# A change to a kernel

A Trainium2 kernel in Tile. Each change is traced through the code before it is run; then its result is given, and at the end why.

## The inputs

From the reference program:

~~~python
D_MODEL = 1024
BATCH = 1
SEQ = 512
DEPTH = 2
N_META = 16
D_ATTN = 512
D_REC = 512
D_MIX = D_ATTN + D_REC
ATTN_HEADS = 4
ATTN_HEAD_DIM = 64
V_HEAD_DIM = 2 * ATTN_HEAD_DIM
ROPE_DIM = ATTN_HEAD_DIM // 4
ROPE_THETA = 500000.0
REC_BLOCKS = 8
REC_BLOCK_DIM = D_REC // REC_BLOCKS
CONV_WIDTH = 4
LRU_C = 8.0
D_FF = -(-8 * D_MODEL // (3 * 256)) * 256
Q_BLOCK = 128
EPS = 1e-6
N_IN = 3 * D_ATTN + 2 * D_REC
CHUNK = 64
QBLOCK = 128
MIX_WIDTH = D_MODEL
HEAD_DIM = 64
CONV_WIDTH_2 = MIX_WIDTH // 4
CONV_K = 3
ATT_WIDTH = (MIX_WIDTH - CONV_WIDTH_2) // 2
DSA_HEADS = ATT_WIDTH // HEAD_DIM
CHK_HEADS = ATT_WIDTH // HEAD_DIM
ROPE_DIM_2 = HEAD_DIM // 4
IDX_HEADS = 8
IDX_DIM = 32
IDX_ROPE_DIM = IDX_DIM // 4
TOPK_MAX = 256
BAND_CHUNKS = 8
REL_CLIP = 128
REL_SIZE = (CHUNK - 1) + REL_CLIP + 1
MEM_LEN = 256
MEM_HEADS = 4
MEM_HEAD_DIM = D_MODEL // MEM_HEADS
D_FF_2 = 4 * D_MODEL
LN_EPS = 1e-5
ALPHA = (2.0 * DEPTH) ** 0.25
BETA = (8.0 * DEPTH) ** -0.25
def setup_inputs(seed=0):
    out = dict(first_inputs(seed))
    for name, value in second_inputs(seed + 1).items():
        if name != "x":
            out[name + "_2"] = value
    return out
def setup_inputs(seed=0):
    import zlib
    import numpy as np
    out = dict(_drawn_inputs(seed))
    spreads = {}
    factors = {'q_norm_g': 3.429, 'k_norm_g': 3.094, 'lambda_q2': 2.729, 'b_rg': 8.0, 'b_ig': 8.0}
    for name, (base, spread) in spreads.items():
        noise = np.random.default_rng([zlib.crc32(name.encode()), seed]).standard_normal(out[name].shape)
        drawn = base * np.exp(spread * noise) if base else spread * noise
        out[name] = __import__('jax').numpy.asarray(drawn.astype(out[name].dtype))
    for name, factor in factors.items():
        out[name] = (out[name] * factor).astype(out[name].dtype)
    return out
~~~

## The kernel

This version passes the check below. Parts that the changes do not touch are left out, as marked.

~~~python
import itertools
import math
from contextlib import ExitStack
import concourse.bass as bass
import concourse.tile as tile
from concourse import mybir
from concourse._compat import with_exitstack
F32 = mybir.dt.float32
F32R = mybir.dt.float32r
BF = mybir.dt.bfloat16
I32 = mybir.dt.int32
AF = mybir.ActivationFunctionType
OP = mybir.AluOpType
AX = mybir.AxisListType
D = 1024
S = 512
NM = 16
T = S + NM
FF1 = 2816
FF2 = 4096
SWAP = [i + 8 if i < 8 else i - 8 if i < 16 else i for i in range(32)]
G_MIX, G_FFN, QG, KG, SUB, CW, CB, BRG, BIG, LRU, RECG, LAM = 0, 8, 16, 17, 18, 19, 35, 39, 43, 47, 51, 55
N_PAR1 = 59
C_ID, C_BLK, C_MASK = 0, 128, 130
C_COS = C_MASK + 240
C_SIN = C_COS + T
C_INV = C_SIN + T
N_CST = C_INV + 4
LN_G, LN_B, CW2 = 0, 24, 48
N_PAR2 = 54
ALPHA = 4.0 ** 0.25
TWO_PI = (6.28125, float.fromhex("0x1.fb4p-10"), 2 * math.pi - 6.28125 - float.fromhex("0x1.fb4p-10"))
SWAP4 = [i + 4 if i < 4 else i - 4 if i < 8 else i for i in range(32)]
RSQRT = (0.7235756368277992, -0.8286977591370136, 0.7162484347877347, -0.6910104446405826)
LOW = -1e30
TAKEN = -3e38
@with_exitstack
def both_blocks(ctx: ExitStack, tc: tile.TileContext, xT, cst, par1, w1in, w1out, w1gu, w1dn, wgate,
                memT, pos, par2, rel, w2in, w2mix, w2mq, w2mkv, w2mo, w2f1, w2f2, out):
    nc = tc.nc
    consts = ctx.enter_context(tc.tile_pool(name="consts", bufs=1))
    wpool = ctx.enter_context(tc.tile_pool(name="w", bufs=1))
    res = ctx.enter_context(tc.tile_pool(name="res", bufs=1))
    psum = ctx.enter_context(tc.tile_pool(name="psum", bufs=1, space=bass.MemoryType.PSUM))
    BANKS = {"mm": 3, "sc": 2, "tr": 1, "av": 1, "bc": 1}
    EXTRA = {"mix1": None, "ff1": None, "mix2": "tr", "cross": "tr", "ff2": None}
    extra, turns = None, {}
    ALL = [(0, 264), (264, 528)]
    REAL = [(16, 528)]
    h = []
    for k in range(8):
        h.append(res.tile([128, T], F32, name=f"h{k}"))
    cs = consts.tile([128, C_COS], F32)
    ct = consts.tile([128, N_CST - C_COS], F32)
    xa = [(res.tile([128, T], F32R, name=f"xh{k}"), res.tile([128, T], F32R, name=f"xl{k}")) for k in range(8)]
    ident = cs[:, C_ID:C_ID + 128]
    blk = cs[:, C_BLK:C_BLK + 2]
    ones = consts.tile([128, 128], F32)
    nc.vector.memset(ones, 1.0 / D)
    one2 = consts.tile([128, 2], F32)
    nc.vector.memset(one2, 1.0)
    ident_b = consts.tile([128, 128], BF)
    mask_b = consts.tile([128, 240], BF)
    cos1, sin1 = ct[:, :T], ct[:, T:2 * T]
    inv = ct[:, 2 * T:]
    def f(ap):
        return ap.bitcast(F32)
    def weight(src, kt=8):
        raw = wpool.tile([128, 8, 128], F32, name="wraw", bufs=3)
        nc.sync.dma_start(raw[:, :kt], src)
        hi = wpool.tile([128, 8, 128], F32R, name="whi", bufs=3)
        nc.scalar.copy(hi[:, :kt], raw[:, :kt])
        lo = wpool.tile([128, 8, 128], F32R, name="wlo", bufs=3)
        nc.vector.tensor_sub(lo[:, :kt], raw[:, :kt], f(hi[:, :kt]))
        return hi, lo
    def mm3(ps, wh, wl, xh, xl, first, last):
        nc.tensor.matmul(ps, wh, xh, start=first, stop=False)
        nc.tensor.matmul(ps, wh, xl, start=False, stop=False)
        nc.tensor.matmul(ps, wl, xh, start=False, stop=last)
    def bank(name):
        n = turns[name] = turns.get(name, 0) + 1
        if name == extra and n % (BANKS[name] + 1) == 0:
            name = "bc"
        return psum.tile([128, 512], F32, name=name, bufs=BANKS[name])
    def share(part):
        nonlocal extra
        extra = EXTRA[part]
    def proj(w, xs, spans):
        got = []
        for a, b in spans:
            ps = bank("mm")
            for k, (xh, xl) in enumerate(xs):
                mm3(ps[:, :b - a], w[0][:, k], w[1][:, k], xh[:, a:b], xl[:, a:b], k == 0, k == len(xs) - 1)
            got.append((ps[:, :b - a], a, b))
        return got
    def split(hi, lo, x):
        nc.scalar.copy(hi, x)
        nc.vector.tensor_sub(lo, x, f(hi))
    def pieces(p, hi, lo, scale):
        nc.scalar.activation(hi, p, AF.Copy, scale=scale)
        nc.vector.scalar_tensor_tensor(lo, p, scale, f(hi), op0=OP.mult, op1=OP.subtract)
    def rsqrt(pool, v, rows, n):
        y = pool.tile([128, 16], F32, name="nwy", bufs=3)
        t = pool.tile([128, 16], F32, name="nwt", bufs=3)
        v, y, t = v[:rows, :n], y[:rows, :n], t[:rows, :n]
        nc.vector.tensor_scalar(y.bitcast(I32), v.bitcast(I32), -0.5, 1597463007.0, op0=OP.mult, op1=OP.add)
        u = pool.tile([128, 16], F32, name="nwu", bufs=3)[:rows, :n]
# ... lines 108 to 115 left out
    def rnorm(pool, xs, a, b, rhs, n, eps):
        c = rhs.shape[1]
        ch = 88 if (b - a) % 88 == 0 else 128
        J = (b - a) // ch
        ps = bank("av")
        for j in range(J):
            for e, x in enumerate(xs):
                nc.tensor.matmul(ps[:ch, 2 * j:2 * j + 2], x[:, a + ch * j:a + ch * j + ch], rhs[:, :2], start=e == 0,
                                 stop=e == len(xs) - 1)
        v = pool.tile([128, 16], F32, name="nwv", bufs=3)
        nc.vector.tensor_scalar(v[:ch, :2 * J], ps[:ch, :2 * J], 1.0 / n, eps, op0=OP.mult, op1=OP.add)
        y = rsqrt(pool, v, ch, 2 * J)
        got = []
        per = J if J * ch <= 512 else J // 2
        if rhs is blk:
            rep = pool.tile([128, 12, 64], F32, name="nrep", bufs=1)
            nc.scalar.copy(rep[:ch, :2 * J], y[:, :, None].to_broadcast([ch, 2 * J, 64]))
        for j0 in range(0, J, per):
            ps = bank("bc")
            for j in range(j0, j0 + per):
                src = rep[:ch, 2 * j:2 * j + 2].rearrange("p a b -> p (a b)") if rhs is blk else \
                    y[:, 2 * j:2 * j + 1].to_broadcast([ch, 128])
                nc.tensor.transpose(ps[:, ch * (j - j0):ch * (j - j0 + 1)], src, ident[:ch, :ch])
            got.append((ps[:, :ch * per], a + ch * j0, a + ch * (j0 + per)))
        return got
    def sumsq(pool, tiles, a, b):
        acc = pool.tile([128, T], F32, name="ss_acc", bufs=1)
        sq = pool.tile([128, T], F32, name="ss_sq", bufs=1)
        for i, t in enumerate(tiles):
            o = sq if i else acc
            nc.gpsimd.tensor_mul(o[:, a:b], t[:, a:b], t[:, a:b])
            if i:
                nc.gpsimd.tensor_add(acc[:, a:b], acc[:, a:b], sq[:, a:b])
        return [acc]
    WOUT = ((0, 1, 2, 3, 4, 5, 6, 7),)
    PAIRS, HEAD = 4, (4, 2, 3)
    TOPK = (1, 2, 3)
    STEPS2 = ('H', 'I', 'i1', 'i2', 'i3', 'Q1', 'Q0', 'Q2', 'C0', 'd0', 'A00', 'C1', 'A01', 'p', 'A10', 'A11', 'C2', 'v0', 'd2', 'v1', 'p', 'p', 'd3', 'A20', 'd1', 'A21')
    STEPS1 = ("q01", "a0", "q2", "a1", "g01", "q3", "a2", "g2", "a3", "g3")
    QROWS = [(0, 16)] + [(16 + 128 * i, 144 + 128 * i) for i in range(4)]
    KEYS = [128, 256, 384, 512, 528]
    for l in range(2):
        share("mix1")
        lam_init = 0.8 - 0.6 * math.exp(-0.3 * l)
        late = REAL if l == 1 else ALL
        l0 = late[0][0]
        with ExitStack() as lay:
            small = lay.enter_context(tc.tile_pool(name="small", bufs=1))
            par = small.tile([128, N_PAR1], F32)
            nc.sync.dma_start(par, par1[l])
            def col(c):
                return par[:, c:c + 1]
            def prep(gain, a, b):
                for k in range(8):
                    hi, lo = xa[k]
                    nc.scalar.activation(hi[:, a:b], h[k][:, a:b], AF.Copy, scale=col(gain + k))
                    nc.vector.scalar_tensor_tensor(lo[:, a:b], h[k][:, a:b], col(gain + k), f(hi[:, a:b]),
                                                   op0=OP.mult, op1=OP.subtract)
            w0 = None
            if l == 0:
                w0 = weight(w1in[l, 12])
                for k in range(8):
                    nc.sync.dma_start(h[k], xT[k])
                nc.sync.dma_start(cs, cst[:, :C_COS])
                nc.vector.tensor_copy(ident_b, ident)
                nc.vector.tensor_copy(mask_b, cs[:, C_MASK:])
            prep(G_MIX, 0, T)
            if l == 0:
                with tc.tile_pool(name="first", bufs=1) as fp:
                    acc = fp.tile([128, T], F32)
                    for k in range(8):
                        sq = fp.tile([128, T], F32, name="sq", bufs=3)
                        nc.scalar.activation(sq if k else acc, h[k], AF.Square)
                        if k:
                            nc.vector.tensor_add(acc, acc, sq)
                    rows = rnorm(small, [acc], 0, T, one2, D, 1e-6)
            else:
                rows = rnorm(small, sumsq(small, h, 0, T), 0, T, one2, D, 1e-6)
            rbc = small.tile([128, T], F32, name="rbc", bufs=1)
            for p, a, b in rows:
                nc.scalar.copy(rbc[:, a:b], p)
            lt = small.tile([128, 8], F32)
# ... lines 198 to 200 left out
            nc.tensor.matmul(ps[:, :2], ones, lt[:, 0:2], start=True, stop=True)
            nc.scalar.activation(lt[:, 2:4], ps[:, :2], AF.Exp, scale=float(D))
            nc.vector.tensor_sub(lt[:, 4:5], lt[:, 3:4], lt[:, 2:3])
            nc.vector.tensor_scalar(lt[:, 5:6], lt[:, 4:5], -lam_init, None, op0=OP.add)
            neglam = lt[:, 5:6]
            gs = small.tile([128, 10], F32)
# ... lines 207 to 209 left out
            lc = small.tile([128, 9, 4], F32)
            L = par[:, LRU:LRU + 4]
            nc.scalar.activation(lc[:, 0], L, AF.Abs)
            nc.scalar.activation(lc[:, 1], lc[:, 0], AF.Exp, scale=-1.0)
            nc.vector.tensor_scalar(lc[:, 2], lc[:, 1], 2.0, None, op0=OP.add)
            nc.vector.reciprocal(lc[:, 2], lc[:, 2])
# ... lines 216 to 226 left out
            with ExitStack() as mixer:
                actb = mixer.enter_context(tc.tile_pool(name="actb", bufs=1))
                at = mixer.enter_context(tc.tile_pool(name="at", bufs=1))
                with ExitStack() as recs:
                    rec = recs.enter_context(tc.tile_pool(name="rec", bufs=1, side="right"))
                    wg = wpool.tile([128, 8, 128], F32, name="wraw", bufs=3)
                    nc.sync.dma_start(wg, wgate[l])
                    wgh = rec.tile([128, 8, 128], F32R)
                    wgl = rec.tile([128, 8, 128], F32R)
# ... lines 236 to 239 left out
                    for i in range(4):
                        w = weight(w1in[l, 12 + i]) if i or w0 is None else w0
                        xr = rec.tile([128, T + 3], F32, name="xr", bufs=1)
                        nc.gpsimd.memset(xr[:, 0:3], 0.0)
                        for p, a, b in proj(w, xa, ALL):
                            nc.vector.tensor_mul(xr[:, 3 + a:3 + b], p, rbc[:, a:b])
                        xc = rec.tile([128, T], F32, name="xc", bufs=1)
                        nc.scalar.activation(xc, xr[:, 3:], AF.Identity, bias=col(CB + i), scale=col(CW + 12 + i))
                        for j in range(3):
                            nc.vector.scalar_tensor_tensor(xc, xr[:, j:j + T], col(CW + 4 * j + i), xc,
                                                           op0=OP.mult, op1=OP.add)
                        xch = rec.tile([128, T], F32R, name="xch", bufs=1)
                        xcl = rec.tile([128, T], F32R, name="xcl", bufs=1)
                        split(xch, xcl, xc)
                        rg = rec.tile([128, T], F32, name="rg", bufs=1)
                        ig = rec.tile([128, T], F32, name="ig", bufs=1)
                        for gi, g in enumerate((rg, ig)):
                            for a, b in ALL:
                                ps = bank("sc")
                                mm3(ps[:, :b - a], wgh[:, 4 * gi + i], wgl[:, 4 * gi + i], xch[:, a:b], xcl[:, a:b],
                                    True, True)
                                nc.scalar.activation(g[:, a:b], ps[:, :b - a], AF.Tanh, scale=0.5,
                                                     bias=gs[:, 2 + 4 * gi + i:3 + 4 * gi + i])
                        nc.vector.scalar_tensor_tensor(ig, ig, 1.0, xc, op0=OP.add, op1=OP.mult)
                        d = rec.tile([128, T], F32, name="d", bufs=1)
                        nc.scalar.activation(d, rg, AF.Tanh, scale=lc[:, 7, i:i + 1], bias=lc[:, 7, i:i + 1])
                        nc.scalar.activation(rg, rg, AF.Exp, scale=lc[:, 8, i:i + 1], bias=lc[:, 8, i:i + 1])
                        nc.vector.scalar_tensor_tensor(rg, rg, 1.0, d, op0=OP.add, op1=OP.mult)
                        nc.vector.scalar_tensor_tensor(d, rg, 2.0, rg, op0=OP.add, op1=OP.mult)
# ... lines 269 to 273 left out
                        hh = at.tile([128, T], F32, name=f"hh{i}", bufs=1)
# ... lines 275 to 277 left out
                odd = odds.enter_context(tc.tile_pool(name="odd", bufs=1, side="right"))
                heads, mix = {}, [None] * 8
                def qkv(hd):
                    pool = at if hd % 2 == 0 else odd
                    qs = pool.tile([128, 2, T], F32R, name="qs", bufs=1)
                    k1 = pool.tile([128, 2, T], F32R, name="k1", bufs=1)
                    k2 = pool.tile([128, 2, T], F32R, name="k2", bufs=1)
                    for m, gain, spans in ((4 + hd, col(KG), ALL), (hd, gs[:, 0:1], late)):
                        w = weight(w1in[l, m])
                        raw = at.tile([128, T], F32, name="raw", bufs=3)
                        sq = at.tile([128, T], F32, name="sq", bufs=1)
# ... lines 289 to 298 left out
                        hi = at.tile([128, T], F32R, name="nh", bufs=1)
                        lo = at.tile([128, T], F32R, name="nl", bufs=1)
                        split(hi[:, a0:b0], lo[:, a0:b0], raw[:, a0:b0])
                        for e in range(2):
                            r = slice(64 * e, 64 * e + 64)
                            if m < 4:
                                dst = ((qs, 0, hi), (qs, 64, lo))
                            else:
                                dst = ((k1, 0, hi), (k1, 64, hi), (k2, 0, lo), (k2, 64, lo))
                            for t, o, src in dst:
                                nc.sync.dma_start(f(t[o:o + 64, e, a0:b0]), f(src[r, a0:b0]))
                    w = weight(w1in[l, 8 + hd])
                    raw = at.tile([128, T], F32, name="raw", bufs=3)
                    for p, a, b in proj(w, xa, ALL):
                        nc.vector.tensor_mul(raw[:, a:b], p, rbc[:, a:b])
                    vh = pool.tile([128, 5, 128], F32R, name="vh", bufs=1)
                    vl = pool.tile([128, 5, 128], F32R, name="vl", bufs=1)
# ... lines 316 to 326 left out
                def attend1(hd):
                    qs, k1, k2, vh, vl = heads[hd]
                    oT = at.tile([128, T], F32, name="oT", bufs=1)
                    sq = at.tile([128, T], F32, name="osq", bufs=1)
                    for grp in range(2):
                        tiles = ((0, 1, 2) if l == 0 else (1, 2)) if grp == 0 else (3, 4)
                        g0, g1 = QROWS[tiles[0]][0], QROWS[tiles[-1]][1]
                        kts = tiles[-1] + 1
                        ath = at.tile([128, 5, 272], F32R, name="ath", bufs=1)
                        atl = at.tile([128, 5, 272], F32R, name="atl", bufs=1)
# ... lines 337 to 339 left out
                        for i in tiles:
                            q0, q1 = QROWS[i]
                            n = q1 - q0
                            nk = KEYS[i]
                            cut = [(0, max(nk, 256))] if nk <= 512 else [(0, 272), (272, nk)]
                            pr = []
                            st = at.tile([128, 12], F32, name="st", bufs=3)
                            for c in range(2):
                                p = at.tile([128, T], F32, name="p", bufs=3)
                                o = 6 * c
                                pss = []
                                for e, (a, b) in enumerate(cut):
# ... lines 352 to 357 left out
                                    nc.tensor.matmul(ps[:n, :b - a], qs[:, c, q0:q1], k2[:, c, a:b], start=False, stop=True)
                                    nc.vector.tensor_reduce(st[:n, o + e:o + e + 1], ps[:n, :min(b, q1) - a], axis=AX.X,
                                                            op=OP.max, negate=True)
                                    pss.append((ps, a, min(b, nk)))
                                mx = st[:n, o:o + 1]
                                if len(pss) == 2:
                                    mx = st[:n, o + 2:o + 3]
                                    nc.vector.tensor_tensor(mx, st[:n, o:o + 1], st[:n, o + 1:o + 2], OP.min)
                                for e, (ps, a, b) in enumerate(pss):
                                    nc.scalar.activation(p[:n, a:b], ps[:n, :b - a], AF.Exp, bias=mx,
                                                         accum_out=st[:n, o + 3 + e:o + 4 + e])
                                if len(pss) == 2:
                                    nc.vector.tensor_add(st[:n, o + 3:o + 4], st[:n, o + 3:o + 4], st[:n, o + 4:o + 5])
                                nc.vector.reciprocal(st[:n, o + 5:o + 6], st[:n, o + 3:o + 4])
                                pr.append(p)
                            nc.vector.tensor_scalar(st[:n, 11:12], st[:n, 11:12], neglam[:n], None, op0=OP.mult)
                            nc.scalar.activation(pr[1][:n, :nk], pr[1][:n, :nk], AF.Copy, scale=st[:n, 11:12])
                            nc.vector.scalar_tensor_tensor(pr[0][:n, :nk], pr[0][:n, :nk], st[:n, 5:6], pr[1][:n, :nk],
                                                           op0=OP.mult, op1=OP.add)
                            z = q0 - g0
                            full = nk // 128
                            ps = bank("tr")
                            for j in range(full):
                                nc.tensor.transpose(ps[:, 128 * j:128 * j + n], pr[0][:n, 128 * j:128 * j + 128], ident[:n, :n])
                            p3 = ps.rearrange("p (j c) -> p j c", j=4)[:, :full, :n]
                            split(ath[:, :full, z:z + n], atl[:, :full, z:z + n], p3)
                            if nk > 512:
                                ps = bank("tr")
                                nc.tensor.transpose(ps[:16, :n], pr[0][:n, 512:528], ident)
# ... lines 387 to 389 left out
                        for j in range(kts):
                            e = g - 256 if j else 0
                            mm3(ps[:, e:g], vh[:, j], vl[:, j], ath[:, j, e:g], atl[:, j, e:g], j == 0, j == kts - 1)
                        nc.vector.tensor_copy(oT[:, g0:g1], ps[:, :g])
# ... lines 394 to 396 left out
                    hi = actb.tile([128, T], F32R, name=f"bh{hd}")
                    lo = actb.tile([128, T], F32R, name=f"bl{hd}")
                    split(hi[:, l0:], lo[:, l0:], oT[:, l0:])
                    mix[hd] = hi, lo
                def gate(hd):
                    w = weight(w1in[l, 16 + hd])
                    gt = at.tile([128, T], F32, name="raw", bufs=3)
                    for p, a, b in proj(w, xa, late):
                        nc.vector.tensor_mul(gt[:, a:b], p, rbc[:, a:b])
                    nc.scalar.activation(gt[:, l0:], gt[:, l0:], AF.Gelu_apprx_tanh)
                    nc.vector.tensor_mul(hs[hd][:, l0:], hs[hd][:, l0:], gt[:, l0:])
                def recout():
                    rows = rnorm(small, sumsq(small, hs, l0, T), l0, T, one2, 512, 1e-6)
                    t2 = [at.tile([128, 2, T], F32R, name=n, bufs=1) for n in ("qs", "k1", "k2")]
                    t1 = [at.tile([128, 5, 128], F32R, name=n, bufs=1).rearrange("p a b -> p (a b)") for n in ("vh", "vl")]
                    spare = [t[:, e] for t in t2 for e in range(2)] + t1
                    for i in range(4):
                        for p, a, b in rows:
                            nc.vector.scalar_tensor_tensor(hs[i][:, a:b], hs[i][:, a:b], col(RECG + i), p, op0=OP.mult, op1=OP.mult)
                        hi, lo = spare[2 * i], spare[2 * i + 1]
                        split(hi[:, l0:T], lo[:, l0:T], hs[i][:, l0:])
                        mix[4 + i] = hi, lo
                def w_out(ks):
                    for m in range(8):
                        w = weight(w1out[l, m])
                        for a, b in late:
                            ps = bank("mm")
                            for k in ks:
                                mm3(ps[:, :b - a], w[0][:, k], w[1][:, k], mix[k][0][:, a:b], mix[k][1][:, a:b], k == ks[0],
                                    k == ks[-1])
                            nc.vector.tensor_add(h[m][:, a:b], h[m][:, a:b], ps[:, :b - a])
                for step in STEPS1:
                    for c in step[1:]:
                        {"q": qkv, "a": attend1, "g": gate}[step[0]](int(c))
                recout()
                for ks in WOUT:
                    w_out(ks)
                odds.close()
            with ExitStack() as ffn:
                share("ff1")
                ff = ffn.enter_context(tc.tile_pool(name="ff", bufs=1))
                prep(G_FFN, l0, T)
                r2 = small.tile([128, T], F32, name="rbc", bufs=1)
# ... lines 440 to 442 left out
                for nf in (8, 7, 7):
                    ys = []
                    for i in range(nf):
                        wg_ = weight(w1gu[l, 2 * (f0 + i)])
                        sg = ff.tile([128, T], F32, name="sg", bufs=3)
# ... lines 448 to 451 left out
                        su = ff.tile([128, T], F32, name="su", bufs=3)
# ... lines 453 to 455 left out
                        hi = ff.tile([128, T], F32R, name=f"yh{i}")
                        lo = ff.tile([128, T], F32R, name=f"yl{i}")
# ... lines 458 to 464 left out
    FULL = [(0, S)]
    HALF = [(0, 256), (256, 512)]
    QT = [(128 * i, 128 * i + 128) for i in range(4)]
    x2 = [(hi[:, :S], lo[:, :S]) for hi, lo in xa]
    def X(k, a, b):
        return h[k][:, NM + a:NM + b]
    def products(ms, spans, w, xs, evac, after=None):
        ws = {}
        for sp in spans:
            for m in ms:
                if m not in ws:
                    ws[m] = weight(w(m))
                for p, a, b in proj(ws[m], xs, [sp]):
                    evac(m, p, a, b)
            if after:
                after(*sp)
    def phase(nm, w, xs, evac, head=0, tail=0, after=None):
        products(range(head), HALF, w, xs, evac)
        for m in range(head, nm - tail):
            products([m], FULL, w, xs, evac)
        products(range(nm - tail, nm), HALF, w, xs, evac, after)
    with ExitStack() as blk2:
        sm = blk2.enter_context(tc.tile_pool(name="sm", bufs=1))
        tabs = []
        with tc.tile_pool(name="tab", bufs=1) as tb:
            halfpi = tb.tile([128, 1], F32)
            nc.vector.memset(halfpi, math.pi / 2)
            pi = tb.tile([128, S], I32)
            nc.sync.dma_start(pi, bass.AP(tensor=pos.tensor, offset=pos.offset, ap=[[0, 128], [1, S]]))
            pf = tb.tile([128, S], F32)
            nc.vector.tensor_copy(pf, pi)
            for n in range(2):
                ang = tb.tile([128, S], F32, name="ang")
                tn = tb.tile([128, S], F32, name="tn")
                if n:
                    co = sm.tile([128, S], F32, name="co")
                    si = sm.tile([128, S], F32, name="si")
                else:
                    co, si = cos1[:, :S], sin1[:, :S]
                nc.vector.tensor_scalar(ang, pf, inv[:, 2 * n:2 * n + 1], None, op0=OP.mult)
# ... lines 505 to 511 left out
                nc.scalar.activation(ang, ang, AF.Abs)
                nc.scalar.activation(co, ang, AF.Sin, bias=halfpi, scale=-1.0)
                tabs.append((co, si))
        def parts(pool, name, shape=None, **kw):
            return (pool.tile(shape or [128, S], F32R, name=name + "h", **kw),
                    pool.tile(shape or [128, S], F32R, name=name + "l", **kw))
        def rope(p, a, b, tab, swap):
            co, si = tab
            t = sm.tile([128, S], F32, name="rt", bufs=1)
            u = sm.tile([128, S], F32, name="ru", bufs=1)
            nc.vector.stream_shuffle(t[:, a:b], p, swap)
            nc.vector.tensor_mul(u[:, a:b], p, co[:, a:b])
            nc.gpsimd.tensor_mul(t[:, a:b], t[:, a:b], si[:, a:b])
            nc.vector.tensor_add(u[:, a:b], u[:, a:b], t[:, a:b])
            return u[:, a:b]
        class Norm:
            def __init__(self, pool, g, b, xs, store=False):
                self.pool, self.g, self.b, self.xs, self.store = pool, g, b, xs, store
                self.acc = pool.tile([128, S], F32, name="acc")
            def add(self, m, p, a, b, first=True, last=True):
                if first:
                    nc.vector.scalar_tensor_tensor(X(m, a, b), X(m, a, b), ALPHA, p, op0=OP.mult, op1=OP.add)
                else:
                    nc.vector.tensor_add(X(m, a, b), X(m, a, b), p)
                if last:
                    if m == 0:
                        nc.gpsimd.tensor_copy(self.acc[:, a:b], X(m, a, b))
                    else:
                        nc.gpsimd.tensor_add(self.acc[:, a:b], self.acc[:, a:b], X(m, a, b))
            def finish(self, a, b):
# ... lines 542 to 545 left out
                for k in range(8):
                    nc.vector.tensor_sub(X(k, a, b), X(k, a, b), mu)
                    sq = self.pool.tile([128, 256], F32, name=f"nsq{k}")
                    nc.scalar.activation(sq, X(k, a, b), AF.Square)
                    if k % 2 and k < 2 * PAIRS:
                        nc.gpsimd.tensor_add(sq, sq, pairs.pop())
                    pairs.append(sq)
# ... lines 553 to 568 left out
        for l in range(2):
            par = sm.tile([128, N_PAR2], F32, name="par2", bufs=2)
# ... lines 571 to 573 left out
            mixp = keep.enter_context(tc.tile_pool(name="mixp", bufs=1, side="right"))
            mixb = parts(mixp, "mb", [128, 6, S])
            mix = [None, None] + [(mixb[0][:, k], mixb[1][:, k]) for k in range(6)]
            with ExitStack() as mixer:
                mx = mixer.enter_context(tc.tile_pool(name="mx", bufs=1))
                dq = mx.tile([128, 6, S], F32R, name="dq")
                dk = parts(mx, "dk")
                dvv = parts(mx, "dvv", [128, 4, 128])
                iw = mx.tile([128, 4, 8], F32, name="iw")
                sc = [mx.tile([128, QT[i][1]], F32, name=f"isc{i}") for i in range(4)]
                nc.gpsimd.memset(sc[0][:, :128], 0.0)
                nc.gpsimd.memset(sc[0][:64, 64:128], LOW)
                idxs = ExitStack()
                idx = idxs.enter_context(tc.tile_pool(name="idx", bufs=1, side="right"))
                iq = idx.tile([128, 8, S], F32R, name="iq")
                ik = idx.tile([128, S], F32R, name="ik")
                nat, chk, ch = {}, {}, None
                def win(m):
                    return w2in[l, m]
                def natural():
                    return parts(mx, "n", bufs=1)
                def transposed(raw, n):
                    ps = bank("tr")
                    for j in range(4):
                        nc.tensor.transpose(ps[:, 128 * j:128 * j + n], raw[:n, QT[j][0]:QT[j][1]], ident[:n, :n])
                    return ps.rearrange("p (j c) -> p j c", j=4)
                def attend(ps, nk, bias, dst):
                    st = mx.tile([128, 4], F32, name="st", bufs=4)
                    p = mx.tile([128, S + 2], F32, name="p", bufs=2)
                    nc.vector.tensor_tensor_reduce(p[:, :nk], ps[:, :nk], bias, scale=-1.0, scalar=3.4e38, op0=OP.add,
                                                   op1=OP.min, accum_out=st[:, 0:1])
                    nc.scalar.activation(p[:, :nk], p[:, :nk], AF.Exp, bias=st[:, 0:1], scale=-1.0, accum_out=st[:, 1:2])
                    nc.vector.reciprocal(st[:, 2:3], st[:, 1:2])
                    nc.scalar.activation(p[:, :nk], p[:, :nk], AF.Copy, scale=st[:, 2:3])
                    turn(p, nk, dst)
                def turn(p, nk, dst):
                    ps = bank("tr")
                    for j in range(nk // 128):
                        nc.tensor.transpose(ps[:, 128 * j:128 * j + 128], p[:, 128 * j:128 * j + 128], ident)
                    split(dst[0], dst[1], ps[:, :nk].rearrange("p (j c) -> p j c", c=128))
                def scores(q, k1, k2, n):
                    ps = bank("sc")
                    n = max(n, 256)
                    nc.tensor.matmul(ps[:, :n], q, k1[:, :n], start=True, stop=False)
                    nc.tensor.matmul(ps[:, :n], q, k2[:, :n], start=False, stop=True)
                    return ps
                def index_in(m, p, a, b):
                    hi, lo = natural()
                    split(hi, lo, rope(p, a, b, tabs[1], SWAP4))
                    for e in range(4):
                        for o, t in ((0, hi), (32, lo), (64, hi), (96, lo)):
                            nc.sync.dma_start(f(iq[o:o + 32, 4 * m + e]), f(t[32 * e:32 * e + 32]))
                def head_in(m, p, a, b):
                    if m == 2:
                        u = rope(p, a, b, tabs[1], SWAP4)
                        if a == 0:
                            nat[0] = natural()
                        hi = nat[0][0][:, a:b]
                        nc.scalar.copy(hi, u)
                        nc.scalar.copy(ik[:64, a:b], u[:64])
                        nc.vector.tensor_sub(ik[64:, a:b], u[64:], f(hi[64:]))
                    elif m == 4:
                        split(dk[0][:, a:b], dk[1][:, a:b], rope(p, a, b, tabs[0], SWAP))
                    else:
                        if a == 0:
                            nat[1] = mx.tile([128, S], F32, name="bt", bufs=1)
# ... lines 640 to 646 left out
                def H():
                    products(HEAD, HALF, win, x2, head_in)
                def I():
                    products((0, 1), FULL, win, x2, index_in)
                def indexer(i):
                    q0, q1 = QT[i]
                    for hd in range(8):
                        ps = bank("sc")
                        nc.tensor.matmul(ps[:, :q1], iq[:, hd, q0:q1], ik[:, :q1], start=True, stop=True)
                        rl = mx.tile([128, S + 2], F32, name="p", bufs=2)
                        nc.scalar.activation(rl[:, :q1], ps[:, :q1], AF.Relu)
                        if hd:
                            nc.vector.scalar_tensor_tensor(sc[i][:, :q1], rl[:, :q1], iw[:, i, hd:hd + 1], sc[i][:, :q1],
                                                           op0=OP.mult, op1=OP.add)
                        else:
                            nc.vector.tensor_scalar(sc[i][:, :q1], rl[:, :q1], iw[:, i, 0:1], None, op0=OP.mult)
                    nc.gpsimd.memset(sc[i][:64, q1 - 64:q1], LOW)
                def topk(i):
                    n = QT[i][1]
                    for r in range(16):
                        m8 = mx.tile([128, 8], F32, name="m8", bufs=4)
                        nc.vector.max(m8, sc[i][:, :n])
                        nc.vector.match_replace(sc[i][:, :n], m8, sc[i][:, :n], TAKEN)
                        if r % 4 == 3:
                            yield
                    nc.vector.tensor_scalar(sc[i][:, :n], sc[i][:, :n], TAKEN / 2, LOW, op0=OP.is_gt, op1=OP.mult)
                    ready.add(i)
                    yield
                ready = {0}
                bg = itertools.chain(*(topk(i) for i in TOPK))
                def stack(dst, hi, lo):
                    for e in range(2):
                        nc.sync.dma_start(f(dst[e][:64]), f(hi[64 * e:64 * e + 64]))
                        nc.sync.dma_start(f(dst[e][64:]), f(lo[64 * e:64 * e + 64]))
                def Q(k):
                    w = weight(win(5 + k))
                    for p, a, b in proj(w, x2, FULL):
                        hi, lo = natural()
                        pieces(rope(p, a, b, tabs[0], SWAP), hi, lo, 0.125)
                        stack([dq[:, 2 * k], dq[:, 2 * k + 1]], hi, lo)
                def dsa(i):
                    while i not in ready:
                        next(bg)
                    q0, q1 = QT[i]
                    for par_ in range(2):
                        r = slice(64 * par_, 64 * par_ + 64)
                        aT = parts(mx, "da", [128, 4, 3, 128])
                        for n in range(3):
                            ps = scores(dq[:, 2 * n + par_, q0:q1], dk[0], dk[1], q1)
                            attend(ps, q1, sc[i][:, :q1], (aT[0][:, :i + 1, n], aT[1][:, :i + 1, n]))
                        ps = bank("av")
                        for j in range(i + 1):
                            mm3(ps[:, :384], dvv[0][:, j], dvv[1][:, j], aT[0][:, j], aT[1][:, j], j == 0, j == i)
                        p3 = ps[r, :384].rearrange("p (n c) -> p n c", n=3)
                        split(mixb[0][r, 0:3, q0:q1], mixb[1][r, 0:3, q0:q1], p3)
                def open_ch():
                    idxs.close()
                    return keep.enter_context(tc.tile_pool(name="ch", bufs=1, side="right"))
                def C(pr):
                    ks = [[ch.tile([128, S], F32R, name=n, bufs=3) for n in ("ck1", "ck2", "cq")] for e in range(2)]
                    w = weight(win(8 + 3 * pr))
                    for p, a, b in proj(w, x2, FULL):
                        hi, lo = natural()
                        split(hi, lo, p)
                        stack([ks[0][0], ks[1][0]], hi, hi)
                        stack([ks[0][1], ks[1][1]], lo, lo)
                    w = weight(win(9 + 3 * pr))
                    for p, a, b in proj(w, x2, FULL):
                        hi, lo = natural()
                        pieces(p, hi, lo, 0.125)
                        stack([ks[0][2], ks[1][2]], hi, lo)
                    w = weight(win(10 + 3 * pr))
                    raw = sm.tile([128, S], F32, name="rt", bufs=1)
                    for p, a, b in proj(w, x2, FULL):
                        nc.scalar.copy(raw, p)
                    cv = parts(mx, "cv", [128, 4, 128], bufs=2)
                    split(cv[0], cv[1], transposed(raw, 128))
                    chk[pr] = ks, cv
                def A(pr, e):
                    ks, cv = chk[pr]
                    k1, k2, q = ks[e]
                    r = slice(64 * e, 64 * e + 64)
                    bt = mx.tile([128, S], F32, name="bt", bufs=1)
                    nc.sync.dma_start(bt, rel[l, 2 * pr + e])
                    nc.gpsimd.memset(bt[:64, S - 64:], LOW)
                    for g in range(2):
                        aT = parts(mx, "ca", [128, 4, 256], bufs=1)
                        kts = 2 * g + 2
                        for t in aT:
                            nc.gpsimd.memset(f(t[:, kts - 1, 0:128]), 0.0)
                        for z in range(2):
                            i = 2 * g + z
                            q0, q1 = QT[i]
                            ps = scores(q[:, q0:q1], k1, k2, q1)
                            attend(ps, q1, bt[:, S - q1:], [t[:, :i + 1, 128 * z:128 * z + 128] for t in aT])
                            next(bg, None)
                        ps = bank("av")
                        for j in range(kts):
                            mm3(ps[:, :256], cv[0][:, j], cv[1][:, j], aT[0][:, j], aT[1][:, j], j == 0, j == kts - 1)
                        o = slice(256 * g, 256 * g + 256)
                        split(mixb[0][r, 3 + pr, o], mixb[1][r, 3 + pr, o], ps[r, :256])
                def conv(n):
                    u = mx.tile([128, S + 2], F32, name="p", bufs=2)
                    y = sm.tile([128, S], F32, name="rt", bufs=1)
                    nc.gpsimd.memset(u[:, :2], 0.0)
                    w = weight(win(17 + 3 * n))
                    for p, a, b in proj(w, x2, FULL):
                        nc.scalar.copy(u[:, 2:], p)
                    w = weight(win(18 + 3 * n))
                    for p, a, b in proj(w, x2, FULL):
                        nc.vector.tensor_mul(u[:, 2:], u[:, 2:], p)
                    nc.vector.tensor_scalar(y, u[:, 0:S], par[:, CW2 + n:CW2 + n + 1], None, op0=OP.mult)
                    for j in (1, 2):
                        nc.vector.scalar_tensor_tensor(y, u[:, j:j + S], par[:, CW2 + 2 * j + n:CW2 + 2 * j + n + 1], y,
                                                       op0=OP.mult, op1=OP.add)
                    w = weight(win(19 + 3 * n))
                    for p, a, b in proj(w, x2, FULL):
                        nc.vector.tensor_mul(y, y, p)
                    mix[n] = [ch.tile([128, S], F32R, name=t, bufs=3) for t in (("ck1", "ck2") if n else ("cq", "ck2"))]
                    split(mix[n][0], mix[n][1], y)
                run = {"H": H, "I": I, "i": indexer, "Q": Q, "d": dsa, "C": C, "A": A, "v": conv,
                       "p": lambda: next(bg, None)}
                for step in STEPS2:
                    if step[0] in "CAv" and ch is None:
                        ch = open_ch()
                    run[step[0]](*(int(c) for c in step[1:]))
            share("cross")
            cross = ExitStack()
            kvp = cross.enter_context(tc.tile_pool(name="kvp", bufs=1))
            mems = ExitStack()
            mp = mems.enter_context(tc.tile_pool(name="mp", bufs=1))
            ln = Norm(mp, LN_G, LN_B, x2)
            phase(8, lambda m: w2mix[l, m], mix, ln.add, tail=2, after=ln.finish)
            mem = [parts(mp, f"mem{k}", [128, 256]) for k in range(8)]
            for k in range(8):
                mr = kvp.tile([128, 256], F32, name="mr", bufs=2)
                nc.sync.dma_start(mr, memT[k])
                split(mem[k][0], mem[k][1], mr)
            mk = [parts(kvp, f"mk{k}", [128, 256]) for k in range(8)]
            mv = parts(kvp, "mv", [128, 2, D])
            for m in range(8):
                w = weight(w2mkv[l, m])
                for p, a, b in proj(w, mem, [(0, 256)]):
                    split(mk[m][0], mk[m][1], p)
            for c in range(4):
                pss = [bank("mm")[:, :256] for _ in range(2)]
                for e in range(2):
                    w = [t.rearrange("p a b -> p (a b)").rearrange("p (a b) -> p a b", b=256) for t in weight(w2mkv[l, 8 + 2 * c + e])]
                    for j, ps in enumerate(pss):
                        for k in range(4):
                            hi, lo = mem[4 * e + k]
                            mm3(ps, hi[:, QT[j][0]:QT[j][1]], lo[:, QT[j][0]:QT[j][1]], w[0][:, k], w[1][:, k],
                                e + k == 0, e + k == 4)
                for j, ps in enumerate(pss):
                    o = slice(256 * c, 256 * c + 256)
                    split(mv[0][:, j, o], mv[1][:, j, o], ps)
            mems.close()
            keep.close()
            with cross:
                cr = cross.enter_context(tc.tile_pool(name="cr", bufs=1))
                mop = cross.enter_context(tc.tile_pool(name="mop", bufs=1, side="right"))
                mo = [parts(mop, f"mo{k}") for k in range(8)]
                def heads(m, p, a, b):
                    if m % 2 == 0 and a == 0:
                        qs[m] = parts(cr, "mq0", bufs=2)
                        qs[m + 1] = parts(cr, "mq1", bufs=2)
                    pieces(p, qs[m][0][:, a:b], qs[m][1][:, a:b], 1.0 / 16)
                    if m % 2 and b == S:
                        head_(m // 2)
                def head_(hd):
                    aT = parts(cr, "ma", [128, 2, S])
                    for i in range(4):
                        q0, q1 = QT[i]
# ... lines 820 to 823 left out
                        st = cr.tile([128, 4], F32, name="st", bufs=4)
                        p = cr.tile([128, 256], F32, name="p", bufs=3)
                        nc.vector.tensor_reduce(st[:, 0:1], ps[:, :256], axis=AX.X, op=OP.max, negate=True)
                        nc.scalar.activation(p, ps[:, :256], AF.Exp, bias=st[:, 0:1], accum_out=st[:, 1:2])
                        nc.vector.reciprocal(st[:, 2:3], st[:, 1:2])
                        nc.vector.tensor_scalar(p, p, st[:, 2:3], None, op0=OP.mult)
                        turn(p, 256, [t[:, :, q0:q1] for t in aT])
                    for e in range(2):
                        ps = bank("av")
                        o = slice(256 * hd + 128 * e, 256 * hd + 128 * e + 128)
                        for j in range(2):
                            mm3(ps, mv[0][:, j, o], mv[1][:, j, o], aT[0][:, j], aT[1][:, j], j == 0, j == 1)
                        split(mo[2 * hd + e][0], mo[2 * hd + e][1], ps)
                qs = {}
# ... lines 838 to 840 left out
            with ExitStack() as ffn:
                share("ff2")
                ff = ffn.enter_context(tc.tile_pool(name="ff", bufs=1))
                ln = Norm(ff, LN_G + 16, LN_B + 16, x2 if l == 0 else None, l == 1)
                for part in range(4):
                    ys = [parts(ff, f"y{i}") for i in range(8)]
                    def up(m, p, a, b):
                        r = ff.tile([128, S], F32, name="r", bufs=3)
                        nc.scalar.activation(r[:, a:b], p, AF.Relu)
                        nc.gpsimd.tensor_mul(r[:, a:b], r[:, a:b], r[:, a:b])
                        split(ys[m][0][:, a:b], ys[m][1][:, a:b], r[:, a:b])
                    phase(8, lambda m: w2f1[l, 8 * part + m], x2, up, head=0 if part else 3)
                    phase(8, lambda m: w2f2[l, m, :, 8 * part:8 * part + 8], ys,
                          lambda m, p, a, b: ln.add(m, p, a, b, part == 0, part == 3),
                          tail=3 if part == 3 else 0, after=ln.finish if part == 3 else None)
def _tiles(w):
    import numpy as np
    L, K, N = w.shape
    return np.ascontiguousarray(w.reshape(L, K // 128, 128, N // 128, 128).transpose(0, 3, 2, 1, 4))
def _values(w):
    import numpy as np
    L, K, N = w.shape
    return np.ascontiguousarray(w.reshape(L, 2, 4, 128, N // 256, 256).transpose(0, 4, 1, 3, 2, 5)).reshape(L, N // 128, 128, 8, 128)
def _cols(v, n):
    L = v.shape[0]
    return v.reshape(L, n, 128).transpose(0, 2, 1)
def _second_in(w):
    import numpy as np
    offs = np.cumsum((0, 256, 256, 256, 384, 64, 64, 256, 32, 8, 384, 384, 384))
    cb, cc, ch, dq, dk, dv, iq, ik, iw, cq, ck, cv = (w[:, :, a:b] for a, b in zip(offs[:-1], offs[1:]))
    got = [iq, ik, ik, ik, ik, dv, iw, np.zeros((2, D, 56), w.dtype), dk, dk, dq]
    for p in range(3):
        got += [t[:, :, 128 * p:128 * p + 128] for t in (ck, cq, cv)]
    for p in range(2):
        got += [t[:, :, 128 * p:128 * p + 128] for t in (cc, ch, cb)]
    return np.concatenate(got, 2)
def kernel(**inputs):
# ... lines 878 to 939 left out
    for name, a in arrays.items():
        args.append(nc.dram_tensor(name, a.shape, mybir.dt.from_np(a.dtype), kind="ExternalInput").ap())
    args.append(nc.dram_tensor("out_0_dram", (8, 128, S), F32, kind="ExternalOutput").ap())
# ... lines 943 to 948 left out
~~~

## The check

Each version is built for the chip and then run in the instruction-level simulator with its race detector on. The run must end, and the outputs must be finite and agree with the reference within bounds. A version can fail by a data race, a semaphore race, a deadlock, NaN or inf, wrong values, a read of memory that it has not written, or a refusal by the build. The simulator fills memory that was never written with NaN and refuses most reads of bytes that still belong to an earlier tile. Tile gives a tile its slot at its first write; tiles of one tag take their slots in the order in which the code first writes them, while other ready work may be reordered; a deadlock over slots is found when the kernel is built. The race detector takes semaphore waits and drains, with what follows from them, as order. Queue order serves between TensorE's matmuls and transposes, except in the row-tile case below; on another engine it does not order a compute instruction's write after an earlier compute instruction's read, whatever the distance. It also counts as data races, when nothing orders them, two engines on one PSUM bank and 32-partition quadrant, reads included; two matmuls from different row tiles of one tiling mode into one bank and quadrant; and two Pool instructions in which different Q7 cores both read or both write the same 16 partitions, the cores being counted from each operand's start partition. A wait on an engine's compute instruction covers its earlier compute instructions. Most reads of SBUF or PSUM bytes last written under another tensor's name are refused, padding included.

## Change 1, to the kernel above

~~~diff
--- before.py
+++ after.py
@@ -690,7 +690,7 @@
                     q0, q1 = QT[i]
                     for par_ in range(2):
                         r = slice(64 * par_, 64 * par_ + 64)
-                        aT = parts(mx, "da", [128, 4, 3, 128])
+                        aT = [t.rearrange("p (j n c) -> p j n c", j=4, n=3) for t in parts(mx, "aT", [128, 1536], bufs=2)]
                         for n in range(3):
                             ps = scores(dq[:, 2 * n + par_, q0:q1], dk[0], dk[1], q1)
                             attend(ps, q1, sc[i][:, :q1], (aT[0][:, :i + 1, n], aT[1][:, :i + 1, n]))
@@ -719,7 +719,7 @@
                     raw = sm.tile([128, S], F32, name="rt", bufs=1)
                     for p, a, b in proj(w, x2, FULL):
                         nc.scalar.copy(raw, p)
-                    cv = parts(mx, "cv", [128, 4, 128], bufs=2)
+                    cv = parts(mx, "cv", [128, 4, 128], bufs=1)
                     split(cv[0], cv[1], transposed(raw, 128))
                     chk[pr] = ks, cv
                 def A(pr, e):
@@ -730,7 +730,7 @@
                     nc.sync.dma_start(bt, rel[l, 2 * pr + e])
                     nc.gpsimd.memset(bt[:64, S - 64:], LOW)
                     for g in range(2):
-                        aT = parts(mx, "ca", [128, 4, 256], bufs=1)
+                        aT = [t[:, :1024].rearrange("p (j c) -> p j c", j=4) for t in parts(mx, "aT", [128, 1536], bufs=2)]
                         kts = 2 * g + 2
                         for t in aT:
                             nc.gpsimd.memset(f(t[:, kts - 1, 0:128]), 0.0)
~~~

### Trace

1. Hunks in order.
 - `dsa`: `aT` moves from tag `da` (one slot, `[128, 4, 3, 128]`) to tags `aTh`/`aTl`, `[128, 1536]`, `bufs=2`, viewed as j=4, n=3, c=128.
 - `C`: `cv` (tags `cvh`/`cvl`, `[128, 4, 128]`) goes from two slots to one.
 - `A`: `aT` moves from tag `ca` (one slot) to the same `aTh`/`aTl`, viewed through `t[:, :1024]` as j=4, c=256.

2. Space in `mx`, bytes per partition. Before: `da` 2 x 6144 = 12288, `ca` 2 x 4096 = 8192, `cv` 2 x 2 x 2048 = 8192; sum 28672. After: `aT` 2 x 2 x 6144 = 24576, `cv` 2 x 2048 = 4096; sum 28672. Growth is zero, so space is not a new question.

3. View in `dsa`: 4 x 3 x 128 = 1536, so the strides match the old shape. For d0, i=0, `attend` writes `aT[0][:, :1, n]` for n = 0, 1, 2, and `mm3` reads `aT[0][:, 0]`, 384 columns, all written. For i=3, j runs 0..3, and each n writes j 0..3. No unwritten byte is read.

4. View in `A`: 4 x 256 = 1024. At g=0, kts=2: the memset fills j=1, columns 0:128; z=0 writes j=0, 0:128; z=1 writes j=0..1, 128:256. The matmuls read j=0 and j=1, all 256 columns. At g=1, kts=4: the memset fills j=3, 0:128; z=0 (i=2) writes j=0..2; z=1 writes j=0..3 at 128:256. Everything read is covered under the new tile's own name. The memset goes through a float32 bitcast into SBUF by Pool, which is legal there.

5. Slot order of `aT`. `STEPS2` runs d0 (two tiles per part), then A00 (two), A01 and so on. Each tile is written and last read inside its own `par_` or `g` trip, before the third tile of the tag is first written. Two slots suffice, and the scores and turns do not straddle trips in code order. This closes.

6. `cv` with one slot: is the old tile dead before the next is written? The steps read `'C0', 'd0', 'A00', 'C1', 'A01', 'p', 'A10', 'A11', 'C2'`. C0 writes cv0. A00 reads cv0. C1 then does `split(cv[0], cv[1], transposed(raw, 128))` into cv1. A01 comes after it and takes `ks, cv = chk[pr]` with pr=0, so it reads cv0 in `mm3(ps[:, :256], cv[0][:, j], cv[1][:, j], ...)`. With one slot, cv1's first write needs cv0 released, and cv0's release depends on A01's matmuls, traced later in the code. Formerly cv1 took the second slot, and C2's tile came after A01 had finished with cv0.

7. Could A01 be scheduled ahead of C1's split, freeing cv0? A01 is other ready work only if nothing it needs waits on that split. C1's `transposed` takes `bank("tr")` and its only reader is the split into cv1, so that PSUM tile stays live until the split has run. A01's `turn` also takes `bank("tr")`. `BANKS` gives `tr` one slot.

8. Does the spare bank open a way round? If `extra` is `"tr"`, `n % 2 == 0` sends every second call to `bc`, also one slot. Let C1's call be number n. A01's g=0 has z=0 at n+1 and z=1 at n+2; the loop has no other `tr` call between, and `next(bg, None)` runs only `topk`, which takes no bank. So n+1 gets the other bank, and n+2 gets the bank C1 holds. Its tile, of the same tag, is first written after C1's tile is released. If the spare is not in force, n+1 already collides. (The `share("mix2")` line is in an omitted part; both cases end alike.)

9. The cycle: A01's second turn waits for C1's bank; the bank waits for the split into cv1; the split waits for the cv slot; the slot waits for A01's `mm3` with cv0, including g=1's, which needs the aT that the turns fill. g=0's own matmuls read columns 128:256 from z=1, so they are behind it too. No reordering of other work breaks this.

10. Remaining `ck1`/`ck2`/`cq` tags with three slots are unchanged: C1's second tile takes C0's e=0 slot, whose reader A00 stands before C1. That closes.

11. Forecast: the `aT` merge holds in shape, space and coverage. The single `cv` slot makes C1 and A01 wait on each other on every schedule, which should be found over slots when the kernel is built.

Verdict before the run: it deadlocks (chance of passing: 3 in 100).

### Result

The version deadlocked.

~~~text
DeadlockException: Deadlock detected!
Tile aTl_14071 (needed by I-14073, InstMemset from kernel.py::736) is waiting for a slot of tag 'aTl' (without tag= or offset=, a tile's tag is its name) of pool 'mx' (bufs=2); all of that tag's slots are held by aTl_13929, aTl_13982.
Tile aTh_14070 (needed by I-14072, InstMemset from kernel.py::736) is waiting for a slot of tag 'aTh' (without tag= or offset=, a tile's tag is its name) of pool 'mx' (bufs=2); all of that tag's slots are held by aTh_13928, aTh_13981.
Tile cvh_13916 (needed by I-13923, InstTensorCopy from kernel.py::97) is waiting for a slot of tag 'cvh' (without tag= or offset=, a tile's tag is its name) of pool 'mx' (bufs=1); all of that tag's slots are held by cvh_13551.
Tile tr_13955 (needed by I-13956, InstMatmult from kernel.py::612) is waiting for a slot of tag 'tr' (without tag= or offset=, a tile's tag is its name) of pool 'psum' (bufs=1); all of that tag's slots are held by tr_13918.
Tile sc_14127 (needed by I-14128, InstMatmult from kernel.py::617) is waiting for a slot of tag 'sc' (without tag= or offset=, a tile's tag is its name) of pool 'psum' (bufs=2); all of that tag's slots are held by sc_14074, sc_14088.
Tile bt_14197 (needed by I-14198, InstDMACopy from kernel.py::730) is waiting for a slot of tag 'bt' (without tag= or offset=, a tile's tag is its name) of pool 'mx' (bufs=1); all of that tag's slots are held by bt_14067.
Tile p_14078 (needed by I-14079, InstCustomDveAnt from kernel.py::603) is waiting for a slot of tag 'p' (without tag= or offset=, a tile's tag is its name) of pool 'mx' (bufs=2); all of that tag's slots are held by p_13950, p_14016.
Tile ck1_14306 (needed by I-14346, InstDMACopy from kernel.py::679) is waiting for a slot of tag 'ck1' (without tag= or offset=, a tile's tag is its name) of pool 'ch' (bufs=3); all of that tag's slots are held by ck1_13795, ck1_13798, ck1_14303.
[cut]
~~~

## Trying a fix

Steps 6 to 9 found it: cvh_13916 is C1's tile behind C0's cvh_13551, and tr_13955 is A01's turn behind C1's tr_13918. The one-slot `cv` line needs A01 traced before C1; moving it in `STEPS2` keeps that slot count.

~~~diff
--- before.py
+++ after.py
@@ -151,5 +151,5 @@
     PAIRS, HEAD = 4, (4, 2, 3)
     TOPK = (1, 2, 3)
-    STEPS2 = ('H', 'I', 'i1', 'i2', 'i3', 'Q1', 'Q0', 'Q2', 'C0', 'd0', 'A00', 'C1', 'A01', 'p', 'A10', 'A11', 'C2', 'v0', 'd2', 'v1', 'p', 'p', 'd3', 'A20', 'd1', 'A21')
+    STEPS2 = ('H', 'I', 'i1', 'i2', 'i3', 'Q1', 'Q0', 'Q2', 'C0', 'd0', 'A00', 'A01', 'C1', 'p', 'A10', 'A11', 'C2', 'v0', 'd2', 'v1', 'p', 'p', 'd3', 'A20', 'd1', 'A21')
     STEPS1 = ("q01", "a0", "q2", "a1", "g01", "q3", "a2", "g2", "a3", "g3")
     QROWS = [(0, 16)] + [(16 + 128 * i, 144 + 128 * i) for i in range(4)]
~~~

With A01 before C1, every reader of C0's `cv` precedes C1's split, and A11 already precedes C2. No tile grows, and the order of `topk` steps is unchanged because C1 takes none. The alternation between `tr` and `bc` shifts within A01 and C1, but each bank is emptied by its own split. The remaining risk is a second fault around the shared `aT` slots or v1's wait for a `ck2` slot, which looks small. Chance of passing: 92 in 100.

The patched version passed the check.

The run confirms that, with A01 ahead of C1, one `cv` slot and the merged `aT` tags build and pass; the patched version was not run on a chip. The patch cures the fault and keeps every line of the change. It gives up having C1's projections traced between A00 and A01. Restoring `bufs=2` in `C` instead takes back that part of the change, and with the merged `aT` tags kept its 4096 bytes more per partition would not fit in the about 208 KiB of SBUF.

## Why change 1 failed

The deciding rule: a tile takes its slot at its first write, as the check's statement says, and a slot frees only after the last access to its tile, here the last reader. A producer that already holds a resource needed by that reader must therefore not wait for the reader's slot. Before the change, a second `cv` slot let C1's split run and empty its PSUM bank while A01 still had C0's values to read.

On a chip. The build stops while the instructions are being ordered, so no program exists and nothing reaches a chip.

The trace in hindsight. Step 6 decided it, by setting the one `cv` slot against the order C1 before A01; steps 7 to 9 closed the cycle through the PSUM bank. The turn parity in step 8 holds on a recount. Step 8 leaned on a left-out line, the `share("mix2")` call, but argued both cases. Counting ids from `aTh_13928`, the first turn of g=0 would fall near 13941, so the blocked `tr_13955` is likely the second turn, which suggests that the spare bank was in force. The `aT` waits in the message are for A10's tiles, behind A01's, so step 5 stands; the patched version passed with that shared tag in place.

To carry over. When a tag's `bufs` is cut, list the code order of each tile's first write and last read: if a newer tile is written before an older one's last read, check whether that read depends on the newer write, or on a resource that stays held until that write is done, such as a transpose bank.
